# A change to a kernel

A Trainium2 kernel in Tile. Each change is traced through the code before it is run; then its result is given, and at the end why.

## The inputs

From the reference program:

~~~python
D_MODEL = 2048
BATCH = 1
SEQ = 256
DEPTH = 1
MIX_WIDTH = D_MODEL
ATTN_HEAD_DIM = 128
ATTN_WIDTH = MIX_WIDTH // 2
ATTN_HEADS = ATTN_WIDTH // ATTN_HEAD_DIM
MOBA_BLOCK = 256
MOBA_TOPK = 3
MOBA_QCHUNK = 32
REL_BUCKETS = 32
REL_MAX_DIST = 128
SSM_WIDTH = MIX_WIDTH - ATTN_WIDTH
SSM_HEAD_DIM = 64
SSM_HEADS = SSM_WIDTH // SSM_HEAD_DIM
SSM_GROUPS = 2
SSM_HEADS_PER_GROUP = SSM_HEADS // SSM_GROUPS
SSM_STATE = 128
SSM_CONV = 4
SSM_CHUNK = 128
SSM_CONV_CH = SSM_WIDTH + 2 * SSM_GROUPS * SSM_STATE
IN_COLS = 3 * ATTN_WIDTH + SSM_WIDTH + SSM_CONV_CH + SSM_HEADS
FFN_HIDDEN = 256 * (-(-8 * D_MODEL // (3 * 256)))
FFN_CONV = 3
NORM_EPS = 1e-6
NEG = -1e30
kernel_name = 'hybrid_moba_ssd_convffn'
_drawn_inputs = setup_inputs
def setup_inputs(seed: int = 0) -> dict:
    key = jax.random.key(seed)
    ks = jax.random.split(key, 18)
    f32 = jnp.float32
    def normal(k, shape, scale):
        return jax.random.normal(k, shape, f32) * scale
    def gain(k, width):
        return 1.0 + normal(k, (DEPTH, width), 0.02)
    x = normal(ks[0], (BATCH, SEQ, D_MODEL), 1.0)
    rel_bias = normal(ks[1], (REL_BUCKETS, ATTN_HEADS), 0.5)
    ln_mix_pre = gain(ks[2], D_MODEL)
    w_in = normal(ks[3], (DEPTH, D_MODEL, IN_COLS), D_MODEL ** -0.5)
    ssm_conv_w = normal(ks[4], (DEPTH, SSM_CONV, SSM_CONV_CH), SSM_CONV ** -0.5)
    ssm_conv_b = normal(ks[5], (DEPTH, SSM_CONV_CH), 0.02)
    dt0 = jnp.exp(jax.random.uniform(ks[6], (DEPTH, SSM_HEADS), f32, math.log(1e-3), math.log(1e-1)))
    dt_bias = dt0 + jnp.log(-jnp.expm1(-dt0))
    a_log = jnp.log(jax.random.uniform(ks[7], (DEPTH, SSM_HEADS), f32, 1.0, 16.0))
    d_skip = 1.0 + normal(ks[8], (DEPTH, SSM_HEADS), 0.1)
    ssm_norm_w = gain(ks[9], SSM_WIDTH)
    w_out = normal(ks[10], (DEPTH, MIX_WIDTH, D_MODEL), MIX_WIDTH ** -0.5)
    ln_mix_post = gain(ks[11], D_MODEL)
    ln_ffn_pre = gain(ks[12], D_MODEL)
    w_ffn_up = normal(ks[13], (DEPTH, D_MODEL, 2 * FFN_HIDDEN), D_MODEL ** -0.5)
    ffn_conv_w = normal(ks[14], (DEPTH, FFN_CONV, 2 * FFN_HIDDEN), FFN_CONV ** -0.5)
    ffn_conv_b = normal(ks[15], (DEPTH, 2 * FFN_HIDDEN), 0.02)
    w_ffn_down = normal(ks[16], (DEPTH, FFN_HIDDEN, D_MODEL), FFN_HIDDEN ** -0.5)
    ln_ffn_post = gain(ks[17], D_MODEL)
    return {'x': x, 'rel_bias': rel_bias, 'ln_mix_pre': ln_mix_pre, 'w_in': w_in,
            'ssm_conv_w': ssm_conv_w, 'ssm_conv_b': ssm_conv_b, 'dt_bias': dt_bias, 'a_log': a_log,
            'd_skip': d_skip, 'ssm_norm_w': ssm_norm_w, 'w_out': w_out, 'ln_mix_post': ln_mix_post,
            'ln_ffn_pre': ln_ffn_pre, 'w_ffn_up': w_ffn_up, 'ffn_conv_w': ffn_conv_w,
            'ffn_conv_b': ffn_conv_b, 'w_ffn_down': w_ffn_down, 'ln_ffn_post': ln_ffn_post}
def setup_inputs(seed=0):
    import zlib
    import numpy as np
    out = dict(_drawn_inputs(seed))
    spreads = {}
    factors = {'ssm_norm_w': 3.671,
     'ln_mix_post': 3.532,
     'ln_ffn_pre': 3.511,
     'ffn_conv_b': 3.477,
     'ln_ffn_post': 4.892}
    for name, (base, spread) in spreads.items():
        noise = np.random.default_rng([zlib.crc32(name.encode()), seed]).standard_normal(out[name].shape)
        drawn = base * np.exp(spread * noise) if base else spread * noise
        out[name] = jnp.asarray(drawn.astype(out[name].dtype))
    for name, factor in factors.items():
        out[name] = (out[name] * factor).astype(out[name].dtype)
    return out
~~~

## The kernel

This version passes the check below. Lines that stand in the diff are not repeated here, as marked.

~~~python
from contextlib import ExitStack
import numpy as np
import concourse.bass as bass
import concourse.tile as tile
from concourse import mybir
from concourse._compat import with_exitstack
F32 = mybir.dt.float32
F32R = mybir.dt.float32r
I32 = mybir.dt.int32
AF = mybir.ActivationFunctionType
ALU = mybir.AluOpType
AX = mybir.AxisListType
PSUM = bass.MemoryType.PSUM
DRAM = bass.MemoryType.DRAM
P = 128
D = 2048
S = 256
NT = S // P
KT = D // P
H = 8
SH = 16
SG = 2
FF = 5632
NF = FF // P
HALF = NF // 2
EPS = 1e-6
NEG = -1e30
QSCALE = 128.0 ** -0.5
UE = 1024
# ... lines 30 to 55 stand in the diff
        return self.ready.pop(0)
@with_exitstack
def decoder_layer(ctx, tc, x, xT, win, wdt, wout, wup, wdown, relb, vec, cols, mconv, fconv,
                  consts, onehot, out):
    nc = tc.nc
    ctx.enter_context(nc.allow_non_contiguous_dma(reason="overlapping rows of the bias table"))
    pers = ctx.enter_context(tc.tile_pool(name="pers", bufs=1))
    wp = ctx.enter_context(tc.tile_pool(name="wp", bufs=1))
    acc = ctx.enter_context(tc.tile_pool(name="acc", bufs=4, space=PSUM))
    msc = ctx.enter_context(tc.tile_pool(name="msc", bufs=4, space=PSUM))
    aux = nc.gpsimd.dma_start
    def row_bcast(off, n):
        return bass.AP(tensor=vec.tensor, offset=vec.offset + off, ap=[[0, P], [1, n]])
    def psum(name):
        return msc.tile([P, 512], F32, name=name, tag="m")
    def tok(t):
        return slice(t * P, (t + 1) * P)
    def chunk(c):
# ... lines 74 to 90 stand in the diff
        return mean_rsqrt(a, 1.0 / n)
    def along_tokens(dst, rs):
        ps = psum("prb")
        for t in range(NT):
            nc.tensor.transpose(ps[:, tok(t)], rs[t].to_broadcast([P, P]), ident)
        nc.scalar.copy(dst, ps[:, :S])
    def square_sum(dst, src):
        junk = pers.tile([P, 512], F32, name="junk", tag="junk", bufs=1)
        nc.scalar.activation(junk, src, AF.Square, accum_out=dst)
    def split_evac(dst, k, ts, ps):
        hi, lo = dst[0][:, k, ts], dst[1][:, k, ts]
        nc.scalar.copy(hi, ps)
        nc.vector.tensor_tensor(lo, ps, f32(hi), op=ALU.subtract)
    def split_scaled(dst, k, ts, src, w):
        hi, lo = dst[0][:, k, ts], dst[1][:, k, ts]
        nc.scalar.activation(hi, src, AF.Copy, scale=w)
        nc.vector.scalar_tensor_tensor(lo, src, w, f32(hi), op0=ALU.mult, op1=ALU.subtract)
    def cols_part(ps, w, aT, k, j):
        ah, al = aT
        s = tok(j)
        nc.tensor.matmul(ps, w[0][:, s], ah[:, k, :], start=(k == 0), stop=False)
        nc.tensor.matmul(ps, w[0][:, s], al[:, k, :], start=False, stop=False)
        nc.tensor.matmul(ps, w[1][:, s], ah[:, k, :], start=False, stop=(k == KT - 1))
    def cols_tile(ps, aT):
        for u in range(2):
            w = ws.take()
# ... lines 117 to 122 stand in the diff
            for j in range(8):
                for i, ps in enumerate(pss):
                    cols_part(ps, w[i], aT, u * 8 + j, j)
            for _ in pss:
                ws.fetch()
    def col_psum():
        return acc.tile([P, 512], F32, name="pa", tag="a")[:, :S]
    def chunk_psums():
        return [acc.tile([P, 512], F32, name="pa", tag="a") for _ in range(NT)]
    def rows_part(ps, w, aT, k0, t, first, last):
        ah, al = aT
        for j in range(2):
            s = chunk(j)
            a, b = ah[:, k0 + j, tok(t)], al[:, k0 + j, tok(t)]
            nc.tensor.matmul(ps, a, w[0][:, s], start=(first and j == 0), stop=False)
            nc.tensor.matmul(ps, a, w[1][:, s], start=False, stop=False)
            nc.tensor.matmul(ps, b, w[0][:, s], start=False, stop=(last and j == 1))
    def rows_chunk(pss, aT, kts, first=True, last=True, stagger=0, done=None):
        n = len(kts)
        for i in range(n - stagger):
            w = ws.take()
            for t in range(NT):
                rows_part(pss[t], w, aT, kts[i], t, first and i == 0, last and i == n - 1)
# ... lines 146 to 155 stand in the diff
    ws = Weights(nc, wp, [win[i] for i in range(win.shape[0])]
                 + [wout[i] for i in range(wout.shape[0])]
                 + [w for half in range(2)
                    for w in [wup[half * 88 + i] for i in range(88)]
                    + [wdown[half * 44 + i] for i in range(44)]])
# ... lines 161 to 168 stand in the diff
        mx = mctx.enter_context(tc.tile_pool(name="mx", bufs=1))
        mT = [mx.tile([P, KT, S], F32R, name=f"m{c}") for c in "hl"]
        with ExitStack() as actx:
# ... lines 172 to 230 stand in the diff
            nc.scalar.activation(e, e, AF.Exp)
            nc.vector.tensor_scalar(s1, e, 2.0, None, op0=ALU.add)
            nc.vector.reciprocal(s1, s1)
            nc.vector.tensor_tensor(s1, s1, e, op=ALU.mult)
            nc.vector.tensor_tensor(s2, s1, s1, op=ALU.mult)
            nc.vector.tensor_scalar(q1, s2, 2.0 / 17, 2.0 / 15, op0=ALU.mult, op1=ALU.add)
            for c in (13, 11, 9, 7, 5, 3, 1):
                nc.vector.tensor_tensor(q1, q1, s2, op=ALU.mult)
                nc.vector.tensor_scalar(q1, q1, 2.0 / c, None, op0=ALU.add)
            nc.vector.tensor_tensor(q1, q1, s1, op=ALU.mult)
            nc.vector.scalar_tensor_tensor(dts, dxr, 0.0, q1, op0=ALU.max, op1=ALU.add)
            nc.vector.tensor_tensor(adt, dts, aneg[:, None, :].to_broadcast([P, NT, SH]),
                                    op=ALU.mult)
            acs, nacs = small("acs"), small("nacs")
            dec, eacs = (ax.tile([P, SH], F32, name=n) for n in ("dec", "eacs"))
            pc = psum("pc").rearrange("p (t c) -> p t c", t=4)
            for t in range(NT):
                nc.tensor.matmul(pc[:, t, :SH], tri, adt[:, t, :], start=True, stop=True)
            nc.tensor.matmul(pc[:, 2, :SH], ones.to_broadcast([P, P]), adt[:, 0, :], start=True,
                             stop=True)
            nc.vector.tensor_copy(acs, pc[:, :NT, :SH])
            nc.vector.tensor_scalar(nacs, acs, -1.0, None, op0=ALU.mult)
            nc.vector.tensor_tensor(dec, pc[:, 2, :SH], acs[:, 0, :], op=ALU.subtract)
            nc.scalar.activation(dec, dec, AF.Exp)
            nc.scalar.activation(eacs, acs[:, 1, :], AF.Exp)
            pat = psum("pat")
            for t in range(NT):
                nc.tensor.transpose(pat[:SH, tok(t)], acs[:, t, :], ident)
            acr = ax.tile([SH, S], F32, name="acr")
            nc.vector.tensor_copy(acr, pat[:SH, :S])
            acd = dr.tile([SH, S], F32, name="acd")
            aux(out=acd, in_=acr)
            def conv_mix(f, ps, dst):
                wv = mch[:, f, :]
                u, c, th = (ax.tile([P, S], F32, name="cm" + n, tag="cv", bufs=5) for n in "uct")
                nc.vector.tensor_tensor(u, ps, rbc, op=ALU.mult)
                nc.scalar.activation(c, u, AF.Identity, scale=wv[:, 3:4], bias=wv[:, 4:5])
                for sh in (1, 2, 3):
                    nc.vector.scalar_tensor_tensor(c[:, sh:], u[:, :S - sh], wv[:, 3 - sh:4 - sh],
                                                   c[:, sh:], op0=ALU.mult, op1=ALU.add)
                nc.scalar.activation(th, c, AF.Tanh)
                nc.vector.scalar_tensor_tensor(dst, th, 1.0, c, op0=ALU.add, op1=ALU.mult)
            bc = ax.tile([P, 4, S], F32, name="bc")
            xs = [ax.tile([P, 1024], F32, name=f"xs{t}") for t in range(NT)]
# ... lines 275 to 281 stand in the diff
                    cols_tile(pa, hT)
                if f >= 8:
                    conv_mix(f, pa, bc[:, f - 8, :])
                else:
                    xsT = ax.tile([P, S], F32, name="xsT", tag="cv", bufs=5)
                    conv_mix(f, pa, xsT)
                    px = psum("px")
                    for t in range(NT):
                        nc.tensor.transpose(px[:, tok(t)], xsT[:, tok(t)], ident)
                    for t in range(NT):
                        nc.scalar.copy(xs[t][:, tok(f)], px[:, tok(t)])
                if f == 9:
                    pbt = psum("pbt").rearrange("p (g c) -> p g c", c=P)
                    for g in range(SG):
                        nc.tensor.transpose(pbt[:, g, :], bc[:, g, :P], ident)
                    nc.scalar.copy(btok, pbt[:, :SG, :])
                if f == 11:
                    pcb = psum("pcb").rearrange("p (t g c) -> p t g c", t=NT, g=SG)
                    for t in range(NT):
                        for g in range(SG):
                            nc.tensor.matmul(pcb[:, t, g, :], bc[:, g, tok(t)],
                                             bc[:, 2 + g, tok(t)], start=True, stop=True)
                    nc.scalar.copy(cbT, pcb)
            bv = pers.tile([P, 2, D], F32, name="bv", tag="xt", bufs=1)
            bias = bv[:, 0, :].rearrange("p (h c) -> p h c", h=H)
# ... lines 307 to 313 stand in the diff
            for hh in range(2):
                hank = ax.tile([P, 4, S], F32, name="hank", tag="acsb", bufs=2)
                aux(out=hank, in_=bass.AP(tensor=rd.tensor, offset=rd.offset + hh * 4 * RELW,
                                          ap=[[1, P], [RELW, 4], [1, S]]))
                for i in range(2):
                    pb = psum("pb").rearrange("p (h c) -> p h c", h=2)
                    nc.tensor.matmul(pb, flip, hank[:, 2 * i:2 * i + 2, :], start=True, stop=True)
                    h0 = hh * 4 + i * 2
                    nc.scalar.copy(bias[:, h0:h0 + 2, :], pb)
            def per_head(ap, n):
                return ap[:, :, None].to_broadcast([P, n, 64])
            def heads(ap):
                return ap.rearrange("p (h d) -> p h d", d=64)
            prev = ax.tile([P, SG, 512], F32, name="prev")
            def ssd(t, g):
                hs = slice(g * 8, g * 8 + 8)
                xg = xs[t][:, chunk(g)]
                row = ax.tile([P, 8, P], F32, name="row", tag="acsb", bufs=2)
# ... lines 332 to 340 stand in the diff
                    seg = row[:, b * 4:b * 4 + 4, :]
                    for i in range(4):
                        h = g * 8 + b * 4 + i
                        nc.vector.scalar_tensor_tensor(seg[:, i, :], seg[:, i, :],
# ... lines 345 to 351 stand in the diff
                py = psum("py")
                for i in range(8):
                    nc.tensor.matmul(py[:, i * 64:(i + 1) * 64], mts[i // 4][:, i % 4, :],
# ... lines 355 to 361 stand in the diff
                    nc.scalar.copy(prev[:, g, :], pst)
                else:
                    po = psum("po")
                    nc.tensor.matmul(po, bc[:, 2 + g, tok(1)], prev[:, g, :], start=True,
                                     stop=True)
                    yo = ax.tile([P, 512], F32, name="yo", tag="xc", bufs=2)
                    nc.vector.tensor_tensor(heads(yo), heads(po), per_head(eacs[:, hs], 8),
                                            op=ALU.mult)
                    nc.vector.tensor_tensor(xg, xg, yo, op=ALU.add)
            for g in range(SG):
                for t in range(NT):
                    ssd(t, g)
            for c in range(2):
                pss = chunk_psums()
                rows_chunk(pss, hT, range(0, KT, 2))
                for t in range(NT):
                    y = xs[t][:, chunk(c)]
                    sz = ax.tile([P, 512], F32, name="sz", tag="sz", bufs=2)
                    nc.scalar.activation(sz, pss[t], AF.Tanh, scale=rh[:, t:t + 1])
                    nc.vector.scalar_tensor_tensor(sz, sz, 1.0, pss[t], op0=ALU.add, op1=ALU.mult)
                    nc.vector.scalar_tensor_tensor(y, sz, rh[:, t:t + 1], y, op0=ALU.mult,
                                                   op1=ALU.mult)
                    sg = ax.tile([P, 1], F32, name="sg", tag="sg", bufs=2)
                    square_sum(sg, y)
                    rg = mean_rsqrt(sg, 1.0 / 512)
                    nc.vector.tensor_scalar(y, y, rg, None, op0=ALU.mult)
                    pt = psum("pyt").rearrange("p (j c) -> p j c", c=P)
                    for j in range(4):
                        nc.tensor.transpose(pt[:, j, :], y[:, tok(j)], ident)
                    for j in range(4):
                        k = c * 4 + j
                        split_scaled(mT, 8 + k, tok(t), pt[:, j, :], nw[:, k:k + 1])
            for c in range(2):
                pss = chunk_psums()
                rows_chunk(pss, hT, range(0, KT, 2))
                for t in range(NT):
                    nc.scalar.activation(v[:, t, chunk(c)], pss[t], AF.Copy, scale=rr[:, t:t + 1])
            def attention(h, qT, kT):
                lg = psum("lg")
                nc.tensor.matmul(lg[:, :S], qT[:, tok(1)], kT, start=True, stop=True)
                nc.tensor.matmul(lg[:, S:S + P], qT[:, tok(0)], kT[:, tok(0)], start=True,
                                 stop=True)
                pm = ax.tile([P, 3 * P], F32, name="pm", tag="pm", bufs=3)
                parts = (slice(0, S), slice(S, S + P))
                nc.vector.tensor_tensor(pm[:, :S], lg[:, :S], bias[:, h, :], op=ALU.add)
                nc.vector.tensor_tensor(pm[:, S:], lg[:, S:S + P], bias[:, h, P:], op=ALU.add)
                st = ax.tile([P, 4], F32, name="st", tag="st", bufs=2)
                for i, p in enumerate(parts):
                    nc.vector.tensor_reduce(st[:, i:i + 1], pm[:, p], axis=AX.X, op=ALU.max)
                nc.vector.tensor_scalar(st[:, :2], st[:, :2], -1.0, None, op0=ALU.mult)
                for i, p in enumerate(parts):
                    nc.scalar.activation(pm[:, p], pm[:, p], AF.Exp, bias=st[:, i:i + 1],
                                         accum_out=st[:, 2 + i:3 + i])
                nc.vector.reciprocal(st[:, 2:], st[:, 2:])
                for i, p in enumerate(parts):
                    nc.vector.tensor_scalar(pm[:, p], pm[:, p], st[:, 2 + i:3 + i], None,
                                            op0=ALU.mult)
                pt = psum("ppt")
                for j, i in enumerate((2, 0, 1)):
                    nc.tensor.transpose(pt[:, tok(j)], pm[:, tok(i)], ident)
                pT = ax.tile([P, 3 * P], F32, name="pT", tag="pm", bufs=3)
                nc.scalar.copy(pT, pt[:, :3 * P])
                po = psum("pav")
                nc.tensor.matmul(po[:, :S], v[:, 0, tok(h)], pT[:, :S], start=True, stop=False)
                nc.tensor.matmul(po[:, P:S], v[:, 1, tok(h)], pT[:, S:], start=False, stop=True)
                split_evac(mT, h, slice(0, S), po[:, :S])
            for h in range(H):
                pq = col_psum()
                cols_tile(pq, hT)
                qT = ax.tile([P, S], F32, name="qT", tag="qk", bufs=4)
                nc.vector.scalar_tensor_tensor(qT, pq, QSCALE, rbc, op0=ALU.mult, op1=ALU.mult)
                pk = col_psum()
                cols_tile(pk, hT)
                kT = ax.tile([P, S], F32, name="kT", tag="qk", bufs=4)
                nc.vector.tensor_tensor(kT, pk, rbc, op=ALU.mult)
                attention(h, qT, kT)
        mm = pers.tile([P, NT, D], F32, name="mm", tag="mm", bufs=1)
        xt = pers.tile([P, NT, D], F32, name="xt", tag="xt", bufs=1)
        for t in range(NT):
            aux(out=xt[:, t, :], in_=x[0, tok(t), :])
# ... lines 442 to 447 stand in the diff
            def fn(t, ps):
                square_sum(ss[0][t][:, c:c + 1], ps)
                nc.vector.tensor_tensor(mm[:, t, chunk(c)], ps, wpost[:, chunk(c)], op=ALU.mult)
            return fn
        r2 = []
        def last_post(t, ps):
            post(3)(t, ps)
            r = row_sum_rsqrt(ss[0][t], D)
            for q in range(4):
# ... lines 457 to 468 stand in the diff
        lo, hi = range(8, KT, 2), range(0, 8, 2)
        first = [chunk_psums() for _ in range(2)]
        for c in range(2):
            rows_chunk(first[c], mT, lo, last=False)
        for c in range(2):
# ... lines 474 to 480 stand in the diff
    wpo = fp.tile([P, D], F32, name="wpo")
    aux(out=wpo, in_=row_bcast(V_FFNPOST, D))
    gT = [fp.tile([P, HALF, S], F32R, name=f"g{c}", tag=f"g{c}") for c in "hl"]
    fa = pers.tile([P, NT, D], F32, name="fa", tag="mm", bufs=1)
    rb2 = pers.tile([P, S], F32, name="rb2", tag="rbc", bufs=1)
    def conv_ffn(f, ps):
        wv = fcv[:, f, :]
        u, c = (fp.tile([P, S], F32, name="cf" + n, tag="cf", bufs=8) for n in "uc")
        nc.vector.tensor_tensor(u, ps, rb2, op=ALU.mult)
        nc.scalar.activation(c, u, AF.Identity, scale=wv[:, 2:3], bias=wv[:, 3:4])
        for sh in (1, 2):
            nc.vector.scalar_tensor_tensor(c[:, sh:], u[:, :S - sh], wv[:, 2 - sh:3 - sh],
                                           c[:, sh:], op0=ALU.mult, op1=ALU.add)
        return c
    def fdone(half, c):
        def fn(t, ps):
            f = fa[:, t, chunk(c)]
            if half == 0:
                nc.scalar.copy(f, ps)
                return
            nc.vector.tensor_tensor(f, ps, f, op=ALU.add)
            square_sum(ss[2][t][:, c:c + 1], f)
            nc.vector.tensor_tensor(f, f, wpo[:, chunk(c)], op=ALU.mult)
            if c < 3:
                return
            r = row_sum_rsqrt(ss[2][t], D)
            for q in range(4):
                cs = chunk(q)
                x1 = xt[:, t, cs]
                if q == 1:
                    nc.scalar.activation(fa[:, t, cs], fa[:, t, cs], AF.Copy, scale=r)
                    nc.gpsimd.tensor_tensor(x1, x1, fa[:, t, cs], op=ALU.add)
                else:
                    nc.vector.scalar_tensor_tensor(x1, fa[:, t, cs], r, x1, op0=ALU.mult,
                                                   op1=ALU.add)
                (nc.sync if q % 2 else nc.scalar).dma_start(out=out[0, tok(t), cs], in_=x1)
        return fn
    for half in range(2):
        for i in range(HALF):
            f = half * HALF + i
            pg, pu = col_psum(), col_psum()
            if f == 0:
                cols_pair([pg, pu], h2)
                along_tokens(rb2, r2)
            else:
                cols_tile(pg, h2)
            cg = conv_ffn(f, pg)
            nc.scalar.activation(cg, cg, AF.Gelu_apprx_tanh)
            if f > 0:
                cols_tile(pu, h2)
            cu = conv_ffn(NF + f, pu)
# ... lines 532 to 540 stand in the diff
    a = w.reshape(k // 1024, 8, P, n // P, P)
    return np.ascontiguousarray(a.transpose(3, 0, 2, 1, 4)).reshape(-1, P, UE)
def _rows_units(w):
    k, n = w.shape
    a = w.reshape(k // 256, 2, P, n // 512, 512)
    return np.ascontiguousarray(a.transpose(3, 0, 2, 1, 4)).reshape(n // 512, k // 256, P, UE)
def _one_hot():
    n = np.arange(256)
    nf = np.maximum(n, 1).astype(np.float32)
    large = 16 + (np.log(nf / np.float32(16)) / np.float32(np.log(8.0)) * np.float32(16)).astype(np.int32)
    bucket = np.where(n < 16, n, np.minimum(large, 31))
    oh = np.zeros((33, RELW), np.float32)
    for m in range(RELW):
        d = 255 - m
        oh[bucket[d] if d >= 0 else 32, m] = 1.0
    return oh
def _constants():
    i = np.arange(P)
    c = np.zeros((P, 4, P), np.float32)
    c[i, 0, i] = 1.0
    c[i, 1, P - 1 - i] = 1.0
    c[:, 2, :] = i[:, None] <= i[None, :]
    c[:, 3, :] = np.where(i[:, None] <= i[None, :], 0.0, NEG)
    return c
def kernel(**inputs):
    import concourse.bacc as bacc
    from concourse.bass_utils import run_bass_kernel_spmd
    a = {n: np.asarray(v) for n, v in inputs.items()}
    w_in, w_out, w_up, w_down = (a[n][0] for n in ("w_in", "w_out", "w_ffn_up", "w_ffn_down"))
    def cols(w):
        return _cols_units(w)
    def rows(w):
# ... lines 573 to 580 stand in the diff
    ssm, att = [4, 5, 6, 7], [0, 1, 2, 3]
    wout = np.concatenate([o[0, ssm], o[1, ssm], o[0, att], o[1, att],
# ... lines 583 to 589 stand in the diff
        t = np.concatenate([w[0], b], axis=0)
        return np.ascontiguousarray(t.reshape(t.shape[0], -1, P).transpose(2, 1, 0))
    f4 = np.float32
    arrays = {
        "x": a["x"],
        "xT": np.ascontiguousarray(a["x"][0].reshape(S, KT, P).transpose(2, 1, 0)),
        "win": win,
        "wdt": wdt,
        "wout": wout,
        "wup": wup,
# ... lines 600 to 608 stand in the diff
        "onehot": _one_hot(),
    }
    nc = bacc.Bacc("TRN2", target_bir_lowering=False, num_devices=1)
    args, feed = [], {}
    for name, arr in arrays.items():
        arr = np.ascontiguousarray(arr)
        feed[f"in_{name}_dram"] = arr
        args.append(nc.dram_tensor(f"in_{name}_dram", arr.shape, mybir.dt.from_np(arr.dtype),
                                   kind="ExternalInput").ap())
    args.append(nc.dram_tensor("out_0_dram", (1, S, D), F32, kind="ExternalOutput").ap())
    with tile.TileContext(nc) as tc:
        decoder_layer(tc, *args)
    r = run_bass_kernel_spmd(nc, [feed], core_ids=[0])
    return r.results[0]["out_0_dram"]
~~~

## The check

Each version is built for the chip and then run in the instruction-level simulator with its race detector on. The run must end, and the outputs must be finite and agree with the reference within bounds. A version can fail by a data race, a semaphore race, a deadlock, NaN or inf, wrong values, a read of memory that it has not written, or a refusal by the build. The simulator fills memory that was never written with NaN and refuses most reads of bytes that still belong to an earlier tile. Tile gives a tile its slot at its first write; tiles of one tag take their slots in the order in which the code first writes them, while other ready work may be reordered; a deadlock over slots is found when the kernel is built. The race detector takes semaphore waits and drains, with what follows from them, as order. Queue order serves between TensorE's matmuls and transposes, except in the row-tile case below; on another engine it does not order a compute instruction's write after an earlier compute instruction's read, whatever the distance. It also counts as data races, when nothing orders them, two engines on one PSUM bank and 32-partition quadrant, reads included; two matmuls from different row tiles of one tiling mode into one bank and quadrant; and two Pool instructions in which different Q7 cores both read or both write the same 16 partitions, the cores being counted from each operand's start partition. A wait on an engine's compute instruction covers its earlier compute instructions. Most reads of SBUF or PSUM bytes last written under another tensor's name are refused, padding included.

## Change 1, to the kernel above

~~~diff
--- before.py
+++ after.py
@@ -30,26 +30,32 @@
 RELW = 384
 RAWB = 4
 SPLB = 4
-V_MIXPOST, V_FFNPOST, V_HEADS = 0, D, 2 * D
+C3 = 88 + 24
+V_MIXPOST, V_FFNPRE, V_FFNPOST, V_HEADS = 0, D, 2 * D, 3 * D
 def f32(ap):
     return ap.bitcast(F32)
 class Weights:
     def __init__(self, nc, pool, units):
         self.nc, self.pool, self.units = nc, pool, units
-        self.fetched, self.taken, self.ready = 0, 0, []
+        self.fetched, self.ready, self.place = 0, [], {}
     def fetch(self):
-        if self.fetched == len(self.units):
-            return
         nc = self.nc
-        src = self.units[self.fetched]
-        self.fetched += 1
-        raw = self.pool.tile([P, UE], F32, name="raw", tag="raw", bufs=RAWB)
-        nc.sync.dma_start(out=raw, in_=src)
-        hi = self.pool.tile([P, UE], F32R, name="whi", tag="whi", bufs=SPLB)
-        nc.scalar.copy(hi, raw)
-        lo = self.pool.tile([P, UE], F32R, name="wlo", tag="wlo", bufs=SPLB)
-        nc.vector.tensor_tensor(lo, raw, f32(hi), op=ALU.subtract)
-        self.ready.append((hi, lo))
+        while self.fetched < len(self.units):
+            i = self.fetched
+            self.fetched += 1
+            raw = self.pool.tile([P, UE], F32, name="raw", tag="raw", bufs=RAWB)
+            nc.sync.dma_start(out=raw, in_=self.units[i])
+            own = i in self.place
+            if own:
+                hi, lo = self.place[i]
+            else:
+                hi, lo = (self.pool.tile([P, UE], F32R, name="w" + n, tag="w" + n, bufs=SPLB)
+                          for n in ("hi", "lo"))
+            nc.scalar.copy(hi, raw)
+            nc.vector.tensor_tensor(lo, raw, f32(hi), op=ALU.subtract)
+            self.ready.append((hi, lo))
+            if not own:
+                return
     def take(self):
         while not self.ready:
             self.fetch()
@@ -74,17 +80,15 @@
         return slice(c * 512, (c + 1) * 512)
     def mean_rsqrt(src, inv):
         w = src.shape[-1]
-        a, y, q = (pers.tile([P, w], F32, name="rs" + n, tag=f"rs{n}{w}", bufs=4) for n in "ayq")
+        a, y, q, r = (pers.tile([P, w], F32, name="rs" + n, tag=f"rs{n}{w}", bufs=4)
+                      for n in "ayqr")
         nc.vector.tensor_scalar(a, src, inv, EPS, op0=ALU.mult, op1=ALU.add)
-        nc.vector.tensor_scalar(q.bitcast(I32), a.bitcast(I32), 1, None,
-                                op0=ALU.logical_shift_right)
-        nc.vector.tensor_scalar(y.bitcast(I32), q.bitcast(I32), -1.0, float(0x5F3759DF),
-                                op0=ALU.mult, op1=ALU.add)
-        for _ in range(3):
-            nc.vector.scalar_tensor_tensor(q, y, -0.5, y, op0=ALU.mult, op1=ALU.mult)
-            nc.vector.tensor_tensor(q, q, a, op=ALU.mult)
-            nc.vector.scalar_tensor_tensor(y, q, 1.5, y, op0=ALU.add, op1=ALU.mult)
-        return y
+        nc.gpsimd.tensor_tensor(y, a, mhalf[:, :w], op=ALU.pow)
+        nc.vector.tensor_tensor(q, y, y, op=ALU.mult)
+        nc.vector.tensor_tensor(q, q, a, op=ALU.mult)
+        nc.vector.tensor_scalar(q, q, -0.5, 1.5, op0=ALU.mult, op1=ALU.add)
+        nc.vector.tensor_tensor(r, y, q, op=ALU.mult)
+        return r
     def row_sum_rsqrt(parts, n):
         a = pers.tile([P, 1], F32, name="rsum", tag="rsum", bufs=4)
         nc.vector.tensor_reduce(a, parts, axis=AX.X, op=ALU.add)
@@ -117,6 +121,13 @@
             for j in range(8):
                 cols_part(ps, w, aT, u * 8 + j, j)
             ws.fetch()
+    def cols_group(pss, aT):
+        for u in range(2):
+            for ps in pss:
+                w = ws.take()
+                for j in range(8):
+                    cols_part(ps, w, aT, u * 8 + j, j)
+                ws.fetch()
     def cols_pair(pss, aT):
         for u in range(2):
             w = [ws.take() for _ in pss]
@@ -146,10 +157,14 @@
             ws.fetch()
         tail = [ws.take() for _ in range(stagger)]
         for t in range(NT):
-            for j, w in enumerate(tail):
+            half = stagger // 2
+            order = list(range(stagger)) if t == 0 else (list(range(half, stagger))
+                                                         + list(range(half)))
+            for o, j in enumerate(order):
                 i = n - stagger + j
-                rows_part(pss[t], w, aT, kts[i], t, first and i == 0, last and i == n - 1)
-                if t == NT - 1:
+                rows_part(pss[t], tail[j], aT, kts[i], t, first and i == 0,
+                          last and o == stagger - 1)
+                if t == NT - 1 and j >= half:
                     ws.fetch()
             if done:
                 done(t, pss[t])
@@ -161,8 +176,12 @@
     cst = pers.tile([P, 4, P], F32, name="cst")
     ident, flip, tri, negm = (cst[:, i, :] for i in range(4))
     ones = tri[:, P - 1:P]
-    cw = pers.tile([P, 40], F32, name="cw")
-    lnm, lnf, nw = cw[:, :KT], cw[:, KT:2 * KT], cw[:, 2 * KT:]
+    cw = pers.tile([P, 24], F32, name="cw")
+    lnm, nw = cw[:, :KT], cw[:, KT:]
+    mhalf = pers.tile([P, 2], F32, name="mhalf")
+    nc.vector.memset(mhalf, -0.5)
+    warm = pers.tile([P, 2], F32, name="warm")
+    nc.scalar.activation(warm, mhalf, AF.Exp)
     rbc = pers.tile([P, S], F32, name="rbc", tag="rbc", bufs=1)
     hT = [pers.tile([P, KT, S], F32R, name=f"h{c}", tag="h", bufs=2) for c in "hl"]
     with ExitStack() as mctx:
@@ -172,59 +191,69 @@
             ax = actx.enter_context(tc.tile_pool(name="ax", bufs=1))
             dr = actx.enter_context(tc.tile_pool(name="dr", bufs=1, space=DRAM))
             xr = pers.tile([P, KT, S], F32, name="xr", tag="mm", bufs=1)
-            aux(out=cw, in_=cols)
-            for g, n in ((0, 4), (4, 4), (8, 8)):
+            nc.sync.dma_start(out=cw, in_=cols)
+            def load_x(g, n):
                 nc.sync.dma_start(out=xr[:, g:g + n, :], in_=xT[:, g:g + n, :])
+                for k in range(g, g + n):
+                    split_scaled(hT, k, slice(0, S), xr[:, k, :], lnm[:, k:k + 1])
+            load_x(0, 4)
+            ws.fetch()
+            load_x(4, 4)
+            for _ in range(3):
                 ws.fetch()
-            aux(out=cst, in_=consts)
+            load_x(8, 8)
             hv = ax.tile([P, 3, SH], F32, name="hv")
-            aux(out=hv, in_=row_bcast(V_HEADS, 48))
+            nc.sync.dma_start(out=hv, in_=row_bcast(V_HEADS, 48))
             wdr = ax.tile([P, KT, SH], F32, name="wdr")
-            aux(out=wdr, in_=wdt)
+            nc.sync.dma_start(out=wdr, in_=wdt)
             mch = ax.tile([P, 12, 5], F32, name="mch")
-            aux(out=mch, in_=mconv)
+            nc.sync.dma_start(out=mch, in_=mconv)
+            nc.sync.dma_start(out=cst, in_=consts)
             rb = ax.tile([33, H], F32, name="rb")
             aux(out=rb, in_=relb)
-            oh = ax.tile([33, RELW], F32, name="oh", tag="t4", bufs=2)
+            oh = ax.tile([33, RELW], F32, name="oh", tag="t4", bufs=1)
             aux(out=oh, in_=onehot)
-            for k in range(KT):
-                split_scaled(hT, k, slice(0, S), xr[:, k, :], lnm[:, k:k + 1])
-            for _ in range(SPLB - 3):
-                ws.fetch()
-            pab = [col_psum() for _ in range(2)]
-            cols_pair(pab, hT)
-            pms = [psum("pms") for _ in range(NT)]
+            sq = []
+            for g in range(4):
+                xg = xr[:, g * 4:g * 4 + 4, :]
+                sq.append(ax.tile([P, 4, S], F32, name="sq", tag="acsb", bufs=2))
+                nc.gpsimd.tensor_tensor(sq[g], xg, xg, op=ALU.mult)
+                if g > 0:
+                    nc.gpsimd.tensor_tensor(sq[g], sq[g], sq[g - 1], op=ALU.add)
+            nc.gpsimd.tensor_tensor(sq[3][:, :2], sq[3][:, :2], sq[3][:, 2:], op=ALU.add)
+            nc.gpsimd.tensor_tensor(sq[3][:, 0], sq[3][:, 0], sq[3][:, 1], op=ALU.add)
+            pab = [col_psum() for _ in range(4)]
+            cols_group(pab, hT)
             ms = ax.tile([P, NT], F32, name="ms")
-            for g in range(4):
-                sq = ax.tile([P, 4, S], F32, name="sq", tag="acsb", bufs=2)
-                nc.gpsimd.tensor_tensor(sq, xr[:, g * 4:g * 4 + 4, :], xr[:, g * 4:g * 4 + 4, :],
-                                        op=ALU.mult)
-                for j in range(4):
-                    for t in range(NT):
-                        nc.tensor.matmul(pms[t][:, :1], sq[:, j, tok(t)], ones,
-                                         start=(g + j == 0), stop=(g + j == 6))
             for t in range(NT):
-                nc.vector.tensor_copy(ms[:, t:t + 1], pms[t][:, :1])
+                pms = psum("pms")
+                nc.tensor.matmul(pms[:, :1], sq[3][:, 0, tok(t)], ones, start=True, stop=True)
+                nc.vector.tensor_copy(ms[:, t:t + 1], pms[:, :1])
             rr = mean_rsqrt(ms, 1.0 / D)
             along_tokens(rbc, [rr[:, t:t + 1] for t in range(NT)])
+            wd = ax.tile([P, KT, 2, SH], F32R, name="wd")
+            nc.scalar.copy(wd[:, :, 0, :], wdr)
+            nc.vector.tensor_tensor(wd[:, :, 1, :], wdr, f32(wd[:, :, 0, :]), op=ALU.subtract)
             rh = ax.tile([P, NT], F32, name="rh")
             nc.vector.tensor_scalar(rh, rr, 0.5, None, op0=ALU.mult)
             nc.vector.tensor_scalar(mch, mch, 0.5, None, op0=ALU.mult)
-            nc.vector.tensor_tensor(wdr, wdr, lnm[:, :, None].to_broadcast([P, KT, SH]),
-                                    op=ALU.mult)
             aneg = ax.tile([P, SH], F32, name="aneg")
             nc.scalar.activation(aneg, hv[:, 1, :], AF.Exp)
             nc.vector.tensor_scalar(aneg, aneg, -1.0, None, op0=ALU.mult)
             def small(name):
                 return ax.tile([P, NT, SH], F32, name=name)
-            pd = psum("pd").rearrange("p (t c) -> p t c", t=NT)
+            pd = [psum("pd").rearrange("p (i c) -> p i c", c=SH) for _ in range(NT)]
             dxr = small("dxr")
             for t in range(NT):
                 for k in range(KT):
-                    nc.tensor.matmul(pd[:, t, :SH], xr[:, k, tok(t)], wdr[:, k, :],
-                                     start=(k == 0), stop=(k == KT - 1))
+                    nc.tensor.matmul(pd[t][:, :2, :], hT[0][:, k, tok(t)], wd[:, k],
+                                     start=(k == 0), stop=False)
+                    nc.tensor.matmul(pd[t][:, 0, :], hT[1][:, k, tok(t)], wd[:, k, 0, :],
+                                     start=False, stop=(k == KT - 1))
             for t in range(NT):
-                nc.vector.scalar_tensor_tensor(dxr[:, t, :], pd[:, t, :SH], rr[:, t:t + 1],
+                nc.scalar.activation(dxr[:, t, :], pd[t][:, 1, :], AF.Copy)
+                nc.vector.tensor_tensor(dxr[:, t, :], dxr[:, t, :], pd[t][:, 0, :], op=ALU.add)
+                nc.vector.scalar_tensor_tensor(dxr[:, t, :], dxr[:, t, :], rr[:, t:t + 1],
                                                hv[:, 0, :], op0=ALU.mult, op1=ALU.add)
             e, s1, s2, q1, dts, adt = (small(n) for n in ("de", "ds", "dss", "dq", "dts", "adt"))
             nc.vector.scalar_tensor_tensor(e, dxr, -1.0, dxr, op0=ALU.mult, op1=ALU.min)
@@ -275,7 +304,7 @@
             btok = ax.tile([P, SG, P], F32, name="btok")
             cbT = ax.tile([P, NT, SG, P], F32, name="cbT")
             for f in (8, 9, 10, 11, 0, 1, 2, 3, 4, 5, 6, 7):
-                if f in (8, 9):
+                if f >= 8:
                     pa = pab[f - 8]
                 else:
                     pa = col_psum()
@@ -307,7 +336,7 @@
             v = bv[:, 1, :].rearrange("p (t c) -> p t c", t=NT)
             pr = psum("pr")
             nc.tensor.matmul(pr[:H, :RELW], rb, oh, start=True, stop=True)
-            rv = ax.tile([H, RELW], F32, name="rv", tag="t4", bufs=2)
+            rv = ax.tile([H, RELW], F32, name="rv", tag="t4", bufs=1)
             nc.vector.tensor_copy(rv, pr[:H, :RELW])
             rd = dr.tile([H, RELW], F32, name="rd")
             aux(out=rd, in_=rv)
@@ -332,9 +361,9 @@
                 aux(out=row, in_=bass.AP(tensor=acd.tensor, offset=acd.offset + g * 8 * S + t * P,
                                          ap=[[0, P], [S, 8], [1, P]]))
                 xc = ax.tile([P, 512], F32, name="xc", tag="xc", bufs=2)
-                nc.vector.tensor_tensor(heads(xc), heads(xg), per_head(dts[:, t, hs], 8),
+                nc.gpsimd.tensor_tensor(heads(xc), heads(xg), per_head(dts[:, t, hs], 8),
                                         op=ALU.mult)
-                nc.vector.tensor_tensor(heads(xg), heads(xg), per_head(hv[:, 2, hs], 8),
+                nc.gpsimd.tensor_tensor(heads(xg), heads(xg), per_head(hv[:, 2, hs], 8),
                                         op=ALU.mult)
                 mts = []
                 for b in range(2):
@@ -345,7 +374,7 @@
                                                        nacs[:, t, h:h + 1], negm,
                                                        op0=ALU.add, op1=ALU.add)
                     nc.scalar.activation(seg, seg, AF.Exp)
-                    nc.vector.tensor_tensor(seg, seg,
+                    nc.gpsimd.tensor_tensor(seg, seg,
                                             cbT[:, t, g, :][:, None, :].to_broadcast([P, 4, P]),
                                             op=ALU.mult)
                     mts.append(seg)
@@ -355,7 +384,7 @@
                                      xc[:, i * 64:(i + 1) * 64], start=True, stop=True)
                 nc.vector.tensor_tensor(xg, xg, py, op=ALU.add)
                 if t == 0:
-                    nc.vector.tensor_tensor(heads(xc), heads(xc), per_head(dec[:, hs], 8),
+                    nc.gpsimd.tensor_tensor(heads(xc), heads(xc), per_head(dec[:, hs], 8),
                                             op=ALU.mult)
                     pst = psum("pst")
                     nc.tensor.matmul(pst, btok[:, g, :], xc, start=True, stop=True)
@@ -442,6 +471,10 @@
         px = mctx.enter_context(tc.tile_pool(name="px", bufs=1))
         wpost = px.tile([P, D], F32, name="wpost")
         aux(out=wpost, in_=row_bcast(V_MIXPOST, D))
+        lnrow = px.tile([P, D], F32, name="lnrow")
+        aux(out=lnrow, in_=row_bcast(V_FFNPRE, D))
+        own = [px.tile([P, 4, UE], F32R, name=f"own{c}") for c in "hl"]
+        ws.place.update({C3 + i: (own[0][:, i, :], own[1][:, i, :]) for i in range(4)})
         ss = [[pers.tile([P, 4], F32, name=f"ss{n}{t}") for t in range(NT)] for n in range(3)]
         h2 = [pers.tile([P, KT, S], F32R, name=f"h2{c}", tag="h", bufs=2) for c in "hl"]
         def post(c):
@@ -457,12 +490,12 @@
                 x1 = xt[:, t, chunk(q)]
                 nc.vector.scalar_tensor_tensor(x1, mm[:, t, chunk(q)], r, x1, op0=ALU.mult,
                                                op1=ALU.add)
+                hl = px.tile([P, 512], F32, name="hl", tag="hl", bufs=2)
+                nc.gpsimd.tensor_tensor(hl, x1, lnrow[:, chunk(q)], op=ALU.mult)
                 pt = psum("pxt").rearrange("p (j c) -> p j c", c=P)
                 for j in range(4):
-                    nc.tensor.transpose(pt[:, j, :], x1[:, tok(j)], ident)
-                for j in range(4):
-                    k = q * 4 + j
-                    split_scaled(h2, k, tok(t), pt[:, j, :], lnf[:, k:k + 1])
+                    nc.tensor.transpose(pt[:, j, :], hl[:, tok(j)], ident)
+                split_evac(h2, slice(q * 4, q * 4 + 4), tok(t), pt)
             for q in range(4):
                 square_sum(ss[1][t][:, q:q + 1], xt[:, t, chunk(q)])
             r2.append(row_sum_rsqrt(ss[1][t], D))
@@ -474,7 +507,7 @@
             rows_chunk(first[c], mT, hi, first=False, done=post(c))
         both = list(lo) + list(hi)
         rows_chunk(chunk_psums(), mT, both, done=post(2))
-        rows_chunk(chunk_psums(), mT, both, stagger=SPLB, done=last_post)
+        rows_chunk(chunk_psums(), mT, both, stagger=8, done=last_post)
     fp = ctx.enter_context(tc.tile_pool(name="fp", bufs=1))
     fcv = fp.tile([P, 2 * NF, 4], F32, name="fcv")
     aux(out=fcv, in_=fconv)
@@ -532,9 +565,13 @@
             nc.vector.tensor_tensor(cu, cg, cu, op=ALU.mult)
             nc.scalar.copy(gT[0][:, i, :], cu)
             nc.vector.tensor_tensor(gT[1][:, i, :], cu, f32(gT[0][:, i, :]), op=ALU.subtract)
+        if half == 1:
+            own = [pers.tile([P, 4, UE], F32R, name=f"end{c}", tag="h", bufs=2) for c in "hl"]
+            n = len(ws.units) - 8
+            ws.place.update({n + i: (own[0][:, i, :], own[1][:, i, :]) for i in range(4)})
         for c in range(4):
             last = half == 1 and c == 3
-            rows_chunk(chunk_psums(), gT, range(0, HALF, 2), stagger=(SPLB if last else 0),
+            rows_chunk(chunk_psums(), gT, range(0, HALF, 2), stagger=(8 if last else 0),
                        done=fdone(half, c))
 def _cols_units(w):
     k, n = w.shape
@@ -573,8 +610,7 @@
         return _rows_units(w).reshape(-1, P, UE)
     xbc = cols(w_in[:, 4096:5632])
     q, k = (cols(w_in[:, o:o + 1024]).reshape(H, 2, P, UE) for o in (0, 1024))
-    pair = [0, 2, 1, 3]
-    win = np.concatenate([xbc[16:20][pair], xbc[20:], xbc[:16], rows(w_in[:, 3072:4096]), rows(w_in[:, 2048:3072]),
+    win = np.concatenate([xbc[16:24:2], xbc[17:24:2], xbc[:16], rows(w_in[:, 3072:4096]), rows(w_in[:, 2048:3072]),
                           np.stack([q, k], axis=1).reshape(-1, P, UE)])
     wdt = np.ascontiguousarray(w_in[:, 5632:].reshape(KT, P, SH).transpose(1, 0, 2))
     o = _rows_units(w_out)
@@ -583,7 +619,7 @@
                            o[2, ssm + att], o[3, ssm + att]])
     up = cols(w_up).reshape(2, NF, 2, P, UE)
     wup = np.ascontiguousarray(up.transpose(1, 0, 2, 3, 4)).reshape(-1, P, UE)
-    wup[:4] = wup[:4][pair]
+    wup[:4] = wup[[0, 2, 1, 3]]
     d = _rows_units(w_down).reshape(4, 2, HALF // 2, P, UE)
     wdown = np.ascontiguousarray(d.transpose(1, 0, 2, 3, 4)).reshape(-1, P, UE)
     def taps(w, b):
@@ -600,9 +636,9 @@
         "wdown": wdown,
         "relb": np.concatenate([a["rel_bias"], np.full((1, H), NEG, f4)]),
         "vec": np.concatenate([a[n].reshape(-1) for n in
-                               ("ln_mix_post", "ln_ffn_post", "dt_bias", "a_log", "d_skip")]),
+                               ("ln_mix_post", "ln_ffn_pre", "ln_ffn_post", "dt_bias", "a_log", "d_skip")]),
         "cols": np.concatenate([a[n].reshape(-1, P).T for n in
-                                ("ln_mix_pre", "ln_ffn_pre", "ssm_norm_w")], axis=1),
+                                ("ln_mix_pre", "ssm_norm_w")], axis=1),
         "mconv": taps(a["ssm_conv_w"], a["ssm_conv_b"]),
         "fconv": taps(a["ffn_conv_w"], a["ffn_conv_b"]),
         "consts": _constants(),
~~~

### Trace

1. The hunks, in order.
- Constants: `C3 = 88 + 24`; the offsets in `vec` move.
- `Weights.fetch`: units in `place` use given buffers; tags `raw`, `whi`, `wlo`, 4 slots each.
- `mean_rsqrt`: Pool `pow` and one Newton step, new tag `rsr*`.
- `cols_group`: four PSUM tiles, interleaved halves.
- `rows_chunk` tail: order per `t`, start/stop flags, fetches for `j >= half`.
- `cw` shrinks to 24 columns; `mhalf` and `warm` are new.
- Prologue: `load_x`, sync DMAs, `sq` sums on Pool, `pab` of 4, `wd` in F32R, `pd` as two tiles.
- `f >= 8` takes its tile from `pab`; `t4` goes to one slot; four `ssd` operations go to Pool.
- `px`: `lnrow`, `own`, `hl`; `split_evac` for h2; `stagger=8` twice; `end` tiles in tag `h`.
- Host: weight order, `vec`, `cols`.

2. Do the unit numbers fit? The columns of `xbc` give 12 x 2 = 24 units, the z rows 2 x 8 = 16, the v rows 16, q/k 8 x 4 = 32: 88. Each output chunk has 8 units, so chunk 3 begins at 88 + 24 = 112 = `C3`. `xbc[16:24:2]` is the first half of f = 8, 9, 10, 11, and `xbc[17:24:2]` the second. `cols_group` takes u=0 for four tiles, then u=1: the same order. `wup[[0, 2, 1, 3]]` is the old pair order. This closes.

3. Can the fetches run out of slots? Four units are fetched at the start, and each use fetches one. After unit 108 is used, `fetch` writes 112..115 into `own` and 116 into a `whi` slot, then returns by `if not own: return`. Units 109, 110 and 111 bring 117, 118 and 119. `ready` then holds 112..119, and the tail takes eight without a fetch. Ordinary slots hold 116..119, exactly 4. In the last `t`, `j >= half` is true for 4..7, placed first, so each of those slots has had its last use when 120..123 are fetched. `place` is filled when about 92 units have been fetched. No slot cycle appears here.

4. The FFN end: `HALF` = 22, so a chunk has 11 units, the tail 8 and the loop 3. `n = len(ws.units) - 8` is the first tail unit. The `end` tiles are 4 x 1024 x 4 = 16,384 bytes, as is an h2 tile (16 x 256 x 4). Their first writes follow the last `cols_tile(..., h2)` in the code, so the tag order is met. `fetch` stops once the list is exhausted.

5. The tail's flags. The changed lines are `rows_part(pss[t], tail[j], aT, kts[i], t, first and i == 0, last and o == stagger - 1)` with `i = n - stagger + j`. Does the start fall on the first matmul of every group?
- FFN: n = 11, so the loop of 3 issues i = 0 for both t, and the tail has i = 3..10. The start is first.
- Output chunk 3: `both` has 4 + 4 = 8 entries, stagger 8, so the loop runs zero times and i = j.
- t = 0: order 0, 1, ..., 7. The start is at o = 0, the stop at o = 7. Correct.
- t = 1: order 4, 5, 6, 7, 0, 1, 2, 3. At o = 0, i = 4, so start is false. At o = 4, i = 0, so `start=(first and j == 0)` is true in the middle of the group. At o = 7, i = 3 and the stop is set.

6. The effect on `pss[1]`. Each `rows_part` writes 512 fp32 columns on 128 partitions, one full bank. The Trainium skill's PSUM page says that a `first_mm` matmul clears the bank's written bits and overwrites its output elements. So at o = 4 the partial sum of units 4..7 is replaced. Those units are `kts` = 0, 2, 4, 6, that is k = 0..7, all eight attention blocks of `mT`. What remains is k = 8..15 only.

7. The opening matmuls for t = 1 also lack a start. `acc` has four slots and earlier chunks have used them with all 512 columns written, so the bits are set and the sum begins on an earlier chunk's finite values. The later overwrite discards that. Whether an accumulating matmul counts as a read of another tile's bytes is not settled by the printed lines; if it does, the refusal would come before the comparison.

8. Does the error reach the output? `last_post(1, ps)` multiplies it by `wpost` into `mm` columns 1536..2047 for tokens 128..255 and adds its squares to `ss[0][1]`. The row scale `r` then changes for all 2048 columns, the result goes into `xt` and h2, and through them to `out`. With half of the contraction missing and `ln_mix_post` multiplied by 3.532, the error is of the order of the values themselves.

9. Prologue values. `sq[3]` gathers groups 0..3, then folds 4 to 2 to 1, and `ones` sums the partitions. `sq[2]` needs the slot of `sq[0]`, whose last reader is the add into `sq[1]`: no cycle. Both operands and outputs are [P, ...] from partition 0, so each Q7 core stays on its own partitions. `cst` and `lnm` have DMA writers under their own names.

10. `wd` no longer carries `lnm`; does the dt product lose the gain? `split_scaled(hT, ..., lnm)` has put it in hT. Plane 0 gets hi·hi and lo·hi, plane 1 hi·lo, and both are started by k = 0, which covers 32 columns. The copy of plane 1 and the add of plane 0 are in SBUF and one PSUM operand each. This closes for the data.

11. Pool operands: `xr`, `sq`, `xc`, `xg`, `dts`, `hv`, `dec`, `seg`, `cbT`, `hl`, `x1`, `lnrow`, `fa`, `mhalf`, `a` and `y` are SBUF, so the ban on PSUM is kept. `mhalf` has width 2 and the calls have width 1 or 2. The Trainium skill does not say whether Pool takes `pow`; the value a^-0.5 with a Newton step is right if it does.

12. Gains: `V_FFNPRE = D` matches `ln_ffn_pre` second in `vec`, and the heads start at 3D. `hl` is scaled before its transpose, and `pt` [P, 4, 128] matches `dst[0][:, k, ts]` with a slice of 4. The squares still use unscaled `xt`.

13. Space with `ax` open, counting 32-byte pads for small tiles: pers about 72,224, wp 49,152, mx 32,768, visible ax 57,296: 211,440 of about 212,800 bytes. With `px` instead (8,192 + 8,192 + 32,768 + 4,096 = 53,248) it is 207,392. Both fit for the printed tiles; omitted lines could add some.

14. Weighing. The certain fault is the late start for t = 1 in output chunk 3, met on every schedule since TensorE matmuls into one tile stay in order. It drops k = 0..7 and leaves finite numbers. The forecast is wrong values; a refusal over the stale bank at the unstarted first matmul is the second possibility, and a refusal of Pool `pow` is less likely.

Verdict before the run: it gives wrong values (chance of passing: 3 in 100).

### Result

The version read memory that it had not written, or went out of bounds.

~~~text
RuntimeError: Attempt to read data for psum tensor pa_3813 (id: 102) accessed memory that's potentially conflicting with
  - pa_3343 (line 142, id: 98)
~~~

## Trying a fix

Steps 5 and 7 found it: `pa_3813` is `pss[1]` of the last output chunk, accumulated without a start over the bits left under `pa_3343`, an earlier `chunk_psums` tile (line 142). The start must follow issue position `o`, and only where `n == stagger`.

~~~diff
--- before.py
+++ after.py
@@ -163,5 +163,6 @@
             for o, j in enumerate(order):
                 i = n - stagger + j
-                rows_part(pss[t], tail[j], aT, kts[i], t, first and i == 0,
+                rows_part(pss[t], tail[j], aT, kts[i], t,
+                          first and n == stagger and o == 0,
                           last and o == stagger - 1)
                 if t == NT - 1 and j >= half:
~~~

With `n` = `stagger` = 8 both groups now start on their first matmul and nowhere else. In the last FFN chunk `n` is 11, so the loop's `i == 0` still gives the only start. Slots, space and fetch order do not change. The remaining risk is a fault that the refusal hid in what runs after it: `split_evac` into h2, or the `end` tiles. Both looked sound when counted, so a pass is likely. Chance of passing: 86 in 100.

The patched version passed the check.

The run confirms that the moved start removes the refusal and that nothing it hid fails the check; it was not run on a chip. The patch cures the fault: both groups of the last output chunk open on their first issued matmul. It adds no order and gives up no part of the change. The printed code shows no other place to mend.

## Why change 1 failed

The check refuses most reads of SBUF or PSUM bytes last written under another tensor's name. By the Trainium skill's PSUM page a matmul without `first_mm` adds wherever the written bit is set, so it needs the old contents.

Before the change the tail took its units in the same order for both t, and with `stagger=SPLB` and n = 8 the loop ran four times, so i = 0 came first.

A chip would compute wrong values (not run): the late start overwrites the sum over k = 0..7, leaving half the contraction.

The trace in hindsight. Steps 5 and 6 reached the faulty flag. Step 7 went wrong: "Whether an accumulating matmul counts as a read of another tile's bytes is not settled by the printed lines". The printed message settles it, and step 7 had itself found the bits set and the adds landing on an earlier chunk's values.

Step 14 then ranked the late start first as certain and the stale add second as possible. Both are certain, and o = 0 comes before o = 4, so the stale add is met first. The patched version has neither.

Step 13's sums come out slightly different on a recount: 72,160 bytes for pers and 57,312 for the visible ax tiles, 211,392 in all, and 207,328 with `px` instead; its conclusion stands. Step 11's open question on Pool `pow` is closed: the patched version, which keeps it, was built and its outputs agreed with the reference.

To carry over. When a change reorders the pieces of a PSUM accumulation, check that start falls on the first matmul issued for each output tile, also where the leading loop is empty, and that it does not recur while the sum is unfinished. If the first matmul lacks it, and an earlier tile's matmuls left the written bits set there, count the first add as a read of the earlier tile, which comes before any wrong sum is compared.
